# A change to a kernel

A Trainium2 kernel in Tile. Each change is traced through the code before it is run; then its result is given, and at the end why.

## The inputs

From the reference program:

~~~python
D_MODEL = 1024
BATCH = 1
SEQ = 512
DEPTH = 1
D_MIX = D_MODEL
CONV_W = D_MIX // 4
LRU_W = (D_MIX - CONV_W) // 2
GLA_V = D_MIX - CONV_W - LRU_W
CONV_K = 31
LRU_CONV_K = 4
LRU_BLOCKS = 6
LRU_BW = LRU_W // LRU_BLOCKS
LRU_C = 8.0
GLA_HEADS = 4
GLA_DV = GLA_V // GLA_HEADS
GLA_DK = GLA_DV // 2
GLA_RANK = 16
GLA_TAU = 16.0
GLA_CHUNK = 64
IN_WIDTH = 2 * CONV_W + 2 * LRU_W + 2 * GLA_HEADS * GLA_DK + GLA_V + GLA_RANK + GLA_V
N_GROUPS = 4
EXPERTS_PER_GROUP = 4
TOP_K = 2
D_EXPERT = D_MODEL // 2
EPS = 1e-6
kernel_name = "hybrid_conv_rglru_gla_hmoe_adaln"
~~~

The reference program's inputs, by name, type and shape:

~~~text
x: float32 [1, 512, 1024]
c: float32 [1, 1024]
w_ada: float32 [1, 1024, 6144]
b_ada: float32 [1, 6144]
g_mix: float32 [1, 1024]
w_in: float32 [1, 1024, 2448]
conv_dw_w: float32 [1, 31, 256]
conv_dw_b: float32 [1, 256]
conv_ln_g: float32 [1, 256]
conv_ln_b: float32 [1, 256]
lru_conv_w: float32 [1, 4, 384]
lru_conv_b: float32 [1, 384]
lru_w_a: float32 [1, 6, 64, 64]
lru_b_a: float32 [1, 384]
lru_w_i: float32 [1, 6, 64, 64]
lru_b_i: float32 [1, 384]
lru_lam: float32 [1, 384]
gla_w_gate: float32 [1, 16, 192]
gla_b_gate: float32 [1, 192]
gla_norm_g: float32 [1, 384]
w_out: float32 [1, 1024, 1024]
g_ffn: float32 [1, 1024]
w_route_group: float32 [1, 1024, 4]
b_route_group: float32 [1, 4]
w_route_expert: float32 [1, 4, 1024, 4]
b_route_expert: float32 [1, 4, 4]
w_gate: float32 [1, 4, 4, 1024, 512]
w_up: float32 [1, 4, 4, 1024, 512]
w_down: float32 [1, 4, 4, 512, 1024]
g_final: float32 [1024]
~~~

## The kernel

This version passes the check below. Parts that the changes do not touch are left out, as marked.

~~~python
from contextlib import ExitStack
import concourse.bass as bass
import concourse.tile as tile
from concourse import mybir
from concourse.masks import make_identity
from concourse._compat import with_exitstack
F32 = mybir.dt.float32
F32R = mybir.dt.float32r
BF16 = mybir.dt.bfloat16
U32 = mybir.dt.uint32
AF = mybir.ActivationFunctionType
ALU = mybir.AluOpType
AX = mybir.AxisListType
PSUM = bass.MemoryType.PSUM
P = 128
D = 1024
T = 512
NT = T // P
KD = D // P
NE = 16
DE = 512
KE = DE // P
EPS = 1e-6
CHUNK = 64
NCH = T // CHUNK
NH = 4
DK = 48
DV = 96
TAU = 16.0
CONV_K = 31
PADIDX = 4096.0
AHEAD = 3
HELD = 13
# ... lines 34 to 41 left out
):
# ... lines 43 to 51 left out
    h2_dram = nc.dram_tensor("h2_rows", (T, D), F32, kind="Internal").ap()
    xo_dram = nc.dram_tensor("xo_rows", (T, D), F32, kind="Internal").ap()
    mod_dram = nc.dram_tensor("mod_rows", (4, D), F32, kind="Internal").ap()
    const = ctx.enter_context(tc.tile_pool(name="const", bufs=1))
    psum = ctx.enter_context(tc.tile_pool(name="psum", bufs=1, space=PSUM))
    def pbank(tag, bufs, name):
        return psum.tile([P, 512], F32, tag=tag, bufs=bufs, name=name)
    def big(name):
        return pbank("pz", 6, name)
    def small(name):
        return pbank("ps", 2, name)
    def mm3(ps, lh, ll, rh, rl, start, stop):
        nc.tensor.matmul(ps, lh, rh, start=start, stop=False)
        nc.tensor.matmul(ps, lh, rl, start=False, stop=False)
        nc.tensor.matmul(ps, ll, rh, start=False, stop=stop)
    def split(hi, lo, src):
        nc.scalar.copy(hi, src)
        return nc.vector.tensor_tensor(lo, src, hi.bitcast(F32), ALU.subtract)
    ident = const.tile([P, P], F32, name="ident")
    make_identity(nc, ident)
    ones = const.tile([P, P], F32, name="ones")
    nc.vector.memset(ones, 1.0)
    zeros = const.tile([P, 7 * 16], F32, name="zeros")
    nc.vector.memset(zeros, 0.0)
    mhalf = const.tile([P, 4], F32, name="mhalf")
    nc.vector.memset(mhalf, -0.5)
    posm = const.tile([P, NT, NE], F32, name="posm")
    wtab = const.tile([P, NT, NE, 3], BF16, name="wtab")
    ptab = const.tile([P, NT, 2], BF16, name="ptab")
    iota1 = const.tile([P, P], F32, name="iota1")
    neg = const.tile([P, 4], F32, name="neg")
    utri = const.tile([P, P], BF16, name="utri")
    onesb = const.tile([P, P], BF16, name="onesb")
    sidx = const.tile([P, NE], U32, name="sidx")
    swt = const.tile([P, NE], F32, name="swt")
    ltok = const.tile([P, 2], F32, name="ltok")
    cntmax = const.tile([1, 1], mybir.dt.int32, name="cntmax")
    def rstd_of(dst, src, n):
        nc.vector.tensor_scalar(dst, src, 1.0 / n, EPS, ALU.mult, ALU.add)
        return nc.gpsimd.tensor_tensor(dst, dst, mhalf[:, 0:dst.shape[1]], ALU.pow)
    def onehot(pool, po, name):
        oh = pool.tile([P, NT, P], BF16, tag="ohs", name=f"ohs{name}")
        nc.vector.tensor_tensor(oh, iota1[:, None, :].broadcast_to((P, NT, P)),
                                po[:, :, None].broadcast_to((P, NT, P)), ALU.is_equal)
        return oh
    def slot_rows(hots, si, name):
        ptb = small(f"ptb{name}")
        for j, oh in enumerate(hots):
            for i in range(NT):
                for v in range(2):
                    nc.tensor.matmul(ptb[:, j:j + 1], oh[:, i, :], ptab[:, i, v:v + 1], start=(i + v == 0),
                                     stop=(i == NT - 1 and v == 1))
        return nc.vector.tensor_scalar(si, ptb[:, 0:len(hots)], PADIDX, None, ALU.add)
    def slot_weights(hots, tabs, sw, name):
        pwt = small(f"pwt{name}")
        for j, (oh, ta) in enumerate(zip(hots, tabs)):
            for i in range(NT):
                nc.tensor.matmul(pwt[:, j * 3:j * 3 + 3], oh[:, i, :], ta[:, i, :], start=(i == 0), stop=(i == NT - 1))
        nc.vector.tensor_reduce(sw, pwt[:, 0:3 * len(hots)].rearrange("p (e v) -> p e v", v=3), axis=AX.X, op=ALU.add)
    fs = ctx.enter_context(ExitStack())
    lts = ctx.enter_context(ExitStack())
    gs = ctx.enter_context(ExitStack())
    es = ctx.enter_context(ExitStack())
    ls_ = ctx.enter_context(ExitStack())
    rings = []
    def add_ring(n, name, side="right"):
        pool = ctx.enter_context(tc.tile_pool(name=name, bufs=n, side=side, reuse_waits="tile"))
        rings.extend([pool] * n)
        return pool
    front = fs.enter_context(tc.tile_pool(name="front", bufs=1))
    wrp = gs.enter_context(tc.tile_pool(name="wrp", bufs=4, side="right"))
    hp = gs.enter_context(tc.tile_pool(name="hp", bufs=1, side="right"))
    early = es.enter_context(tc.tile_pool(name="early", bufs=1, side="right"))
    cs = early.tile([P, KD], F32, name="cs")
    nc.sync.dma_start(cs, c[0].rearrange("(p k) -> p k", k=KD))
    xin = []
    for i in range(NT):
        t = early.tile([P, D], F32, name=f"xin{i}", tag="xin", bufs=4)
        nc.sync.dma_start(t, x[i * P:(i + 1) * P, :])
        xin.append(t)
    gmr = hp.tile([8, P], F32, name="gmr")
    nc.gpsimd.dma_start(gmr, g_mix[0].rearrange("(k p) -> k p", p=P))
    hth = hp.tile([P, KD, T], F32R, name="hth")
    htl = hp.tile([P, KD, T], F32R, name="htl")
    vt = hp.tile([P, P], F32, name="vt")
    a1 = hp.tile([P, KD], F32, name="a1")
    sh1 = hp.tile([P, KD], F32, name="sh1")
    ca32 = hp.tile([P, KD, 32], F32, name="ca32")
    ca = early.tile([P, KD], F32, name="ca")
    nc.scalar.activation(ca, cs, AF.Silu)
    nc.vector.tensor_copy(ca32, ca[:, :, None].broadcast_to((P, KD, 32)))
    pv = small("pv")
    nc.tensor.transpose(pv[:, :8], gmr, ident[:8, :8])
    gmix = hp.tile([P, KD], F32, name="gmix")
    nc.vector.tensor_copy(gmix, pv[:, :8])
    xT = early.tile([P, KD, T], F32, name="xT")
    ss = early.tile([P, NT], F32, name="ss")
    rs = early.tile([P, NT], F32, name="rs")
    def ada_load(c0, n):
        wa = early.tile([P, KD, 2, 256], F32, tag="wa", bufs=3, name=f"wa{c0}")
        for s in range(2):
            nc.sync.dma_start(wa[:, :, s, 0:n],
                              w_ada[:, s * D + c0:s * D + c0 + n].rearrange("(p k) n -> p k n", k=KD))
        brow = early.tile([1, 2, 256], F32, tag="brow", bufs=2, name=f"brow{c0}")
        nc.sync.dma_start(brow[:, :, 0:n],
                          b_ada[:, 0:2 * D].rearrange("o (s n) -> o s n", s=2)[:, :, c0:c0 + n])
        return c0, n, wa, brow
    def ada_first(c0, n, wa, brow):
        pa = small(f"paa{c0}")
        for k in range(0, KD, 2):
            for q in range(4):
                nc.tensor.matmul(pa[32 * q:32 * q + 32, 0:n], ca32[:, k + q % 2, :], wa[:, k + q % 2, q // 2, 0:n],
                                 start=(k == 0), stop=(k == KD - 2 and q % 2 == 1))
        for q in (0, 2):
            nc.tensor.matmul(pa[32 * q:32 * q + 32, 0:n], ones[0:1, 0:32], brow[0:1, q // 2, 0:n],
                             start=False, stop=True)
        sa = early.tile([P, 256], F32, tag="sa", bufs=2, name=f"sa{c0}")
        nc.scalar.copy(sa[:, 0:n], pa[:, 0:n])
        pt = small(f"pat{c0}")
        m = n // P
        for h in range(m):
            nc.tensor.transpose(pt[:, h * P:(h + 1) * P], sa[:, h * P:(h + 1) * P], ident)
        sb = early.tile([P, 2, 4], F32, tag="sb", bufs=2, name=f"sb{c0}")[:, 0:m, :]
        nc.vector.tensor_copy(sb, pt[:, 0:n].rearrange("p (h q r) -> p h q r", h=m, r=32)[:, :, :, 0])
        ks = slice(c0 // P, c0 // P + m)
        nc.vector.tensor_tensor(sh1[:, ks], sb[:, :, 0], sb[:, :, 1], ALU.add)
        nc.vector.tensor_tensor(a1[:, ks], sb[:, :, 2], sb[:, :, 3], ALU.add)
        nc.vector.scalar_tensor_tensor(a1[:, ks], a1[:, ks], 1.0, gmix[:, ks], ALU.add, ALU.mult)
    def h_chunks(c0, n):
        for k in range(c0 // P, (c0 + n) // P):
            hf = early.tile([P, T], F32, tag="hf", bufs=2, name=f"hf{k}")
            nc.vector.tensor_scalar(hf, xT[:, k, :], a1[:, k:k + 1], sh1[:, k:k + 1], ALU.mult, ALU.add)
            made = split(hth[:, k, :], htl[:, k, :], hf)
        return made
    ahead = [ada_load(0, 128)]
    for i in range(NT):
        junk = early.tile([P, D], BF16, tag="junk", bufs=1, name=f"junk{i}")
        nc.scalar.activation(junk, xin[i], AF.Square, accum_out=ss[:, i:i + 1])
        normed = rstd_of(rs[:, i:i + 1], ss[:, i:i + 1], D)
        nc.vector.tensor_scalar_mul(xin[i], xin[i], rs[:, i:i + 1])
        if i == NT - 1:
            ada_first(*ahead[0])
        for hf in range(2):
            pt = big(f"pxt{i}{hf}")
            for kk in range(4):
                k = hf * 4 + kk
                nc.tensor.transpose(pt[:, kk * P:(kk + 1) * P], xin[i][:, k * P:(k + 1) * P], ident)
            copy = nc.vector.tensor_copy if hf else nc.scalar.copy
            copy(xT[:, hf * 4:hf * 4 + 4, i * P:(i + 1) * P], pt.rearrange("p (k t) -> p k t", k=4))
    def load_cols(raw, w, kk, cols):
        off = 0
        for s, n in cols:
            nc.sync.dma_start(raw[:, :, off:off + n],
                              w[kk * 256:(kk + 1) * 256, s:s + n].rearrange("(k p) n -> p k n", p=P))
            off += n
    def split_heads(hi, lo, src, last):
        n = src.shape[1] // DK
        hv = hi.rearrange("p (h q) -> p h q", q=64)
        lv = lo.rearrange("p (h q) -> p h q", q=64)
        sv = src[:, 0:n * DK].rearrange("p (h q) -> p h q", q=DK)
        zv = zeros.rearrange("p (h q) -> p h q", q=16)
        z = 1 if last is not None else 0
        with tc.issue_after(normed.ins):
            nc.gpsimd.tensor_copy(hv[:, z:, DK:], zv[:, 0:n - z])
            nc.gpsimd.tensor_copy(lv[:, z:, DK:], zv[:, 0:n - z])
        split(hv[:, :, 0:DK], lv[:, :, 0:DK], sv)
        if last is not None:
            split(hv[:, 0, DK:], lv[:, 0, DK:], last)
    taps = []
    def steps(name, cols, n, units=(), ntap=0, padded=False):
        raw = None
        for kd in range(KD):
            if kd % 2 == 0:
                raw = wrp.tile([P, 2, 384], F32, tag="wr", bufs=3, name=f"raw_{name}{kd}")
                load_cols(raw, w_in, kd // 2, cols)
            hi = wrp.tile([P, 384], F32R, tag="wh", name=f"hi_{name}{kd}")
            lo = wrp.tile([P, 384], F32R, tag="wl", name=f"lo_{name}{kd}")
            if padded:
                split_heads(hi[:, :n], lo[:, :n], raw[:, kd % 2, 0:NH * DK], None)
            else:
                split(hi[:, :n], lo[:, :n], raw[:, kd % 2, :n])
            yield kd, hi, lo
            for u in units[len(units) * kd // KD:len(units) * (kd + 1) // KD]:
                u()
            for _ in range(ntap):
                if taps:
                    taps.pop(0)()
    def group_cm(name, cols, nt, **kw):
        ps = [big(f"pz_{name}{i}") for i in range(nt)]
        for kd, hi, lo in steps(name, cols, nt * P, **kw):
            for i in range(nt):
                mm3(ps[i], hi[:, i * P:(i + 1) * P], lo[:, i * P:(i + 1) * P],
                    hth[:, kd, :], htl[:, kd, :], kd == 0, kd == KD - 1)
        return ps
    def group_tm(name, cols, n, **kw):
        ps = [big(f"pz_{name}{i}") for i in range(NT)]
        for kd, hi, lo in steps(name, cols, n, **kw):
            for i in range(NT):
                mm3(ps[i][:, :n], hth[:, kd, i * P:(i + 1) * P], htl[:, kd, i * P:(i + 1) * P],
                    hi[:, :n], lo[:, :n], kd == 0, kd == KD - 1)
        return ps
    def load_first(kk):
        rc = early.tile([P, 2, 512], F32, tag="rc", bufs=2, name=f"rc{kk}")
        load_cols(rc, w_in, kk, [(0, 512)])
        rq = early.tile([P, 2, 208], F32, tag="rq", bufs=2, name=f"rq{kk}")
        load_cols(rq, w_in, kk, [(1280, NH * DK), (2048, 16)])
        return rc, rq
    pcv = [big(f"pz_cv{i}") for i in range(4)]
    pq = [big(f"pz_q{i}") for i in range(2)]
    made = h_chunks(0, 128)
    firsts = [load_first(0)]
    ahead.extend([ada_load(128, 128), ada_load(256, 256)])
    for kd in range(KD):
        if kd % 2 == 0:
            rc, rq = firsts.pop(0)
        hi = early.tile([P, 512], F32R, tag="ch", bufs=3, name=f"hi_cv{kd}")
        lo = early.tile([P, 512], F32R, tag="cl", bufs=3, name=f"lo_cv{kd}")
        hq = early.tile([P, 256], F32R, tag="qh", bufs=3, name=f"hi_q{kd}")
        lq = early.tile([P, 256], F32R, tag="ql", bufs=3, name=f"lo_q{kd}")
        with tc.issue_after(made.ins if kd else normed.ins):
            split(hi, lo, rc[:, kd % 2, :])
        with tc.issue_after(made.ins):
            split_heads(hq, lq, rq[:, kd % 2, 0:NH * DK], rq[:, kd % 2, NH * DK:])
        if kd == 0:
            ada_first(*ahead[1])
            h_chunks(128, 128)
        for i in range(4):
            mm3(pcv[i], hi[:, i * P:(i + 1) * P], lo[:, i * P:(i + 1) * P],
                hth[:, kd, :], htl[:, kd, :], kd == 0, kd == KD - 1)
        if kd in (1, 2, 4):
            n = kd // 2 + 2
            firsts.append(load_first(n - 1))
            if n < 4:
                ahead.append(ada_load(n * 256, 256))
            ada_first(*ahead[n])
            h_chunks(*ahead[n][:2])
        for i in range(2):
            mm3(pq[i], hq[:, i * P:(i + 1) * P], lq[:, i * P:(i + 1) * P],
                hth[:, kd, :], htl[:, kd, :], kd == 0, kd == KD - 1)
    vecs = hp.tile([P, P], F32, name="vecs")
    nc.vector.memset(vecs, 0.0)
    R_CW, R_CB, R_LG, R_LB = 0, 62, 64, 66
    R_LCW, R_LCB, R_BA, R_BI, R_LAM, R_GB = 68, 80, 83, 86, 89, 92
    nc.sync.dma_start(vecs[R_CW:R_CW + 62], conv_dw_w[0].rearrange("t (h p) -> (t h) p", p=P))
    nc.sync.dma_start(vecs[R_CB:R_CB + 2], conv_dw_b[0].rearrange("(k p) -> k p", p=P))
    nc.sync.dma_start(
        vecs[R_GB:R_GB + 2].rearrange("r (a q) -> r a q", q=64)[:, :, 0:DK],
        gla_b_gate[0].rearrange("(r a q) -> r a q", a=2, q=DK))
    for r, n, v in ((R_LG, 2, conv_ln_g), (R_LB, 2, conv_ln_b),
                    (R_LCB, 3, lru_conv_b), (R_BA, 3, lru_b_a), (R_BI, 3, lru_b_i), (R_LAM, 3, lru_lam)):
        nc.sync.dma_start(vecs[r:r + n], v[0].rearrange("(k p) -> k p", p=P))
    nc.sync.dma_start(vecs[R_LCW:R_LCW + 12], lru_conv_w[0].rearrange("t (h p) -> (t h) p", p=P))
    pv2 = small("pv2")
    nc.tensor.transpose(pv2[:, :94], vecs[:94, :], ident[:94, :94])
    nc.vector.tensor_copy(vt[:, :94], pv2[:, :94])
    gbn = hp.tile([P, 2], F32, name="gbn")
    nc.vector.tensor_scalar(gbn, vt[:, R_GB:R_GB + 2], -1.0, None, ALU.mult)
    wgp = hp.tile([P, 2 * P], F32, name="wgp")
    with tc.issue_after(normed.ins):
        nc.gpsimd.memset(wgp, 0.0)
    nc.sync.dma_start(wgp[48:64, :].rearrange("r (h q) -> r h q", q=64)[:, :, 0:DK],
                      gla_w_gate[0].rearrange("r (h q) -> r h q", q=DK))
    gnb = hp.tile([P, NH * DV], F32, name="gnb")
    bda = hp.tile([P, 3, P], F32, name="bda")
    bdi = hp.tile([P, 3, P], F32, name="bdi")
    with tc.issue_after(normed.ins):
        nc.gpsimd.memset(bda, 0.0)
        nc.gpsimd.memset(bdi, 0.0)
    for s in range(2):
        nc.sync.dma_start(bda[s * 64:s * 64 + 64, :, s * 64:s * 64 + 64],
                          lru_w_a[0].rearrange("(i s) a b -> s a i b", s=2)[s])
        nc.sync.dma_start(bdi[s * 64:s * 64 + 64, :, s * 64:s * 64 + 64],
                          lru_w_i[0].rearrange("(i s) a b -> s a i b", s=2)[s])
    io = early.tile([P, P], mybir.dt.int32, name="io")
    with tc.issue_after(normed.ins):
        nc.gpsimd.iota(io, pattern=[[1, P]], base=1, channel_multiplier=0)
        nc.gpsimd.tensor_copy(iota1, io)
        pio = early.tile([P, 1], mybir.dt.int32, name="pio")
        nc.gpsimd.iota(pio, pattern=[[0, 1]], base=0, channel_multiplier=1)
        tio = early.tile([P, NT], mybir.dt.int32, name="tio")
        nc.gpsimd.iota(tio, pattern=[[P, NT]], base=-int(PADIDX), channel_multiplier=0)
        nc.gpsimd.tensor_copy(ptab[:, :, 0], pio.broadcast_to((P, NT)))
        nc.gpsimd.tensor_copy(ptab[:, :, 1], tio)
        nc.gpsimd.tensor_scalar(neg, iota1[:, 0:4], 8.0, None, ALU.subtract)
        nc.gpsimd.memset(utri, 1.0)
        nc.gpsimd.affine_select(out=utri, in_=utri, pattern=[[1, P]], compare_op=ALU.is_ge, fill=0.0,
                                base=-1, channel_multiplier=-1)
        nc.gpsimd.memset(onesb, 1.0)
    es.close()
    mid = gs.enter_context(tc.tile_pool(name="mid", bufs=1, side="right", reuse_waits="tile"))
    tmp = gs.enter_context(tc.tile_pool(name="tmp", bufs=2, side="right", reuse_waits="tile"))
    gla = ls_.enter_context(tc.tile_pool(name="gla", bufs=1, side="right", reuse_waits="tile"))
    wbp = ls_.enter_context(tc.tile_pool(name="wbp", bufs=2, side="right", reuse_waits="tile"))
    def t512(name, tag="t", bufs=8):
        return tmp.tile([P, T], F32, tag=tag, bufs=bufs, name=name)
    pab = {}
    def ada_second(j, k):
        col = 2 * D + j * 2048
        if k == 0:
            pab[j] = big(f"pab{j}")
        wa = wbp.tile([P, 2048], F32, tag="wb", name=f"wb{j}{k}")
        nc.sync.dma_start(wa, w_ada[:, col:col + 2048].rearrange("(p k) n -> p k n", k=KD)[:, k, :])
        for q in range(4):
            nc.tensor.matmul(pab[j][32 * q:32 * q + 32, :], ca32[:, k, :], wa[:, q * 512:(q + 1) * 512],
                             start=(k == 0), stop=False)
        if k == KD - 1:
            brow = wbp.tile([1, 2048], F32, tag="wb", name=f"browb{j}")
            nc.sync.dma_start(brow, b_ada[:, col:col + 2048])
            for q in range(4):
                nc.tensor.matmul(pab[j][32 * q:32 * q + 32, :], ones[0:1, 0:32],
                                 brow[0:1, q * 512:(q + 1) * 512], start=False, stop=True)
            sa = wbp.tile([P, 512], F32, tag="wb", name=f"sab{j}")
            nc.scalar.copy(sa, pab[j])
            nc.sync.dma_start(mod_dram.rearrange("(j r) (h n) -> j (r h) n", j=2, h=2)[j], sa[0:P:32, :])
    def ada_units(js):
        return [lambda j=j, k=k: ada_second(j, k) for j, k in js]
    def mixed(*lists):
        keyed = [((n + 0.5) / len(l), m, u) for m, l in enumerate(lists) for n, u in enumerate(l)]
        return [u for _, _, u in sorted(keyed, key=lambda q: q[:2])]
    zq = [t512(f"zq{p}") for p in range(2)]
    for p in range(2):
        nc.scalar.copy(zq[p], pq[p])
    upad = mid.tile([P, 2, CONV_K - 1 + T], F32, name="upad")
    nc.vector.memset(upad[:, :, 0:CONV_K - 1], 0.0)
    cacc = mid.tile([P, 2, T], F32, name="cacc")
    for h in range(2):
        sg = t512(f"sg{h}")
        last_act = nc.scalar.activation(sg, pcv[2 + h], AF.Sigmoid)
        nc.vector.tensor_tensor(upad[:, h, CONV_K - 1:], pcv[h], sg, ALU.mult)
    def tap(h, t):
        r = R_CW + 2 * t + h
        w = vt[:, r:r + 1]
        if t == 0:
            nc.vector.tensor_scalar(cacc[:, h, :], upad[:, h, 0:T], w, vt[:, R_CB + h:R_CB + h + 1],
                                    ALU.mult, ALU.add)
        else:
            nc.vector.scalar_tensor_tensor(cacc[:, h, :], upad[:, h, t:t + T], w, cacc[:, h, :],
                                           ALU.mult, ALU.add)
    taps.extend([lambda h=h, t=t: tap(h, t) for t in range(CONV_K) for h in range(2)])
    scanm = gla.tile([P, T], F32, name="scanm")
    nc.gpsimd.memset(scanm, 1.0)
    nc.gpsimd.memset(scanm.rearrange("p (n c) -> p n c", c=CHUNK)[:, :, 0:1], 0.0)
    at = [gla.tile([P, T], F32, name=f"at{h}") for h in range(NH)]
    bt = [gla.tile([P, NCH, DV], F32, name=f"bt{h}") for h in range(NH)]
    kdt = [[gla.tile([P, NT, P], F32, name=f"kdt{p}{o}") for o in range(2)] for p in range(2)]
    dec = [gla.tile([P, NCH], F32, name=f"dec{p}") for p in range(2)]
    nb = [gla.tile([P, T], F32, name=f"nb{p}") for p in range(2)]
    df = [gla.tile([P, T], F32, name=f"df{p}") for p in range(2)]
    vs = gla.tile([P, NT, NH * DV], F32, name="vs")
    cmask = gla.tile([P, CHUNK], U32, name="cmask")
    cm32 = gla.tile([P, CHUNK], F32, name="cm32")
    nc.gpsimd.memset(cm32, 1.0)
    for hf in range(2):
        nc.gpsimd.affine_select(out=cm32[hf * 64:hf * 64 + 64, :], in_=cm32[hf * 64:hf * 64 + 64, :],
                                pattern=[[1, CHUNK]], compare_op=ALU.is_ge, fill=0.0, base=0,
                                channel_multiplier=-1)
    nc.gpsimd.tensor_copy(cmask, cm32)
    cl = mid.tile([P, 3], F32, name="cl")
    ncl = mid.tile([P, 3], F32, name="ncl")
    lam = vt[:, R_LAM:R_LAM + 3]
    sp = [mid.tile([P, 3], F32, name=f"sp{i}") for i in range(4)]
    ge, gm, cum = {}, {}, {}
    acts = [last_act]
    def act(out, in_, func, **kw):
        with tc.issue_after(acts[-1].ins):
            acts.append(nc.scalar.activation(out, in_, func, **kw))
    def gate1(p):
        pg = small(f"pg{p}")
        nc.tensor.matmul(pg, wgp[:, p * P:(p + 1) * P], zq[0], start=True, stop=True)
        ge[p] = t512(f"lge{p}")
        nc.scalar.activation(ge[p], pg, AF.Abs, bias=vt[:, R_GB + p:R_GB + p + 1])
        gm[p] = t512(f"lgm{p}")
        nc.scalar.activation(gm[p], pg, AF.Relu, bias=gbn[:, p:p + 1], scale=-1.0)
    def gate2(p):
        act(ge[p], ge[p], AF.Exp, scale=-1.0)
    def lam1():
        nc.scalar.activation(sp[0], lam, AF.Abs)
        act(sp[0], sp[0], AF.Exp, scale=-1.0)
        nc.vector.tensor_scalar(sp[1], sp[0], 1.0, None, ALU.add)
    def gate3(p):
        act(ge[p], ge[p], AF.Ln, bias=ones[:, 0:1])
    def lam2():
        act(sp[2], sp[1], AF.Ln)
        nc.vector.tensor_scalar(sp[1], sp[1], 1.0, None, ALU.subtract)
        nc.vector.tensor_scalar(sp[3], sp[1], 0.0, None, ALU.is_equal)
        nc.vector.tensor_tensor(sp[1], sp[1], sp[3], ALU.add)
        nc.vector.tensor_tensor(sp[2], sp[2], sp[3], ALU.add)
        nc.vector.reciprocal(sp[1], sp[1])
        nc.vector.tensor_tensor(sp[2], sp[2], sp[1], ALU.mult)
        nc.vector.tensor_tensor(sp[2], sp[2], sp[0], ALU.mult)
        nc.vector.tensor_scalar(sp[1], lam, -1.0, 0.0, ALU.mult, ALU.max)
        nc.vector.tensor_tensor(sp[2], sp[2], sp[1], ALU.add)
        nc.vector.tensor_scalar(cl, sp[2], -8.0, None, ALU.mult)
        nc.vector.tensor_scalar(ncl, sp[2], 8.0, None, ALU.mult)
    def gate4(p):
        nc.vector.scalar_tensor_tensor(gm[p], gm[p], -1.0, ge[p], ALU.mult, ALU.subtract)
        cum[p] = t512(f"cum{p}")
        nc.vector.tensor_tensor_scan(cum[p], scanm, gm[p], 0.0, ALU.mult, ALU.add)
    def gate5(p):
        eb = t512(f"eb{p}")
        act(eb, cum[p], AF.Exp, scale=1.0 / TAU)
        for a in range(2):
            r = slice(a * 64, a * 64 + 64)
            nc.vector.scalar_tensor_tensor(at[2 * p + a][r, :], zq[p][r, :], DK ** -0.5, eb[r, :],
                                           ALU.mult, ALU.mult)
    def gate6(p):
        cv = cum[p].rearrange("p (n c) -> p n c", c=CHUNK)
        act(dec[p], cv[:, :, CHUNK - 1], AF.Exp, scale=1.0 / TAU)
        act(nb[p], cum[p], AF.Exp, scale=-1.0 / TAU)
        nc.vector.tensor_tensor(df[p].rearrange("p (n c) -> p n c", c=CHUNK),
                                cv[:, :, CHUNK - 1:CHUNK].broadcast_to((P, NCH, CHUNK)), cv, ALU.subtract)
        act(df[p], df[p], AF.Exp, scale=1.0 / TAU)
    both = range(2)
    gates = [lambda p=p: gate1(p) for p in both] + [lambda p=p: gate2(p) for p in both] + [lam1] \
        + [lambda p=p: gate3(p) for p in both] + [lam2] \
        + [lambda p=p, g=g: g(p) for p in both for g in (gate4, gate5, gate6)]
    pz = group_cm("lx", [(512, 384)], 3, ntap=2, units=mixed(gates, ada_units([(0, k) for k in range(4)])))
    xps, xb = [], [gla.tile([P, T], F32, name=f"xb{i}") for i in range(3)]
    ra = [gla.tile([P, T], F32, name=f"ra{i}") for i in range(3)]
    th = [gla.tile([P, T], F32, name=f"th{i}") for i in range(3)]
    hl = [mid.tile([P, T], F32, name=f"hl{i}") for i in range(3)]
    for i in range(3):
        xp = tmp.tile([P, 3 + T], F32, tag="xp", bufs=3, name=f"xp{i}")
        nc.gpsimd.memset(xp[:, 0:3], 0.0)
        nc.scalar.copy(xp[:, 3:], pz[i])
        xps.append(xp)
    def lru_tap(i, t):
        r = R_LCW + 3 * t + i
        w = vt[:, r:r + 1]
        if t == 0:
            nc.vector.tensor_scalar(xb[i], xps[i][:, 0:T], w, vt[:, R_LCB + i:R_LCB + i + 1], ALU.mult, ALU.add)
        else:
            nc.vector.scalar_tensor_tensor(xb[i], xps[i][:, t:t + T], w, xb[i], ALU.mult, ALU.add)
    def lru_gates(i):
        pr = small(f"pr{i}")
        nc.tensor.matmul(pr, bda[:, i, :], xb[i], start=True, stop=True)
        act(ra[i], pr, AF.Sigmoid, bias=vt[:, R_BA + i:R_BA + i + 1])
        pi = small(f"pi{i}")
        nc.tensor.matmul(pi, bdi[:, i, :], xb[i], start=True, stop=True)
        ig = t512(f"ig{i}")
        act(ig, pi, AF.Sigmoid, bias=vt[:, R_BI + i:R_BI + i + 1])
        nc.vector.tensor_tensor(xb[i], ig, xb[i], ALU.mult)
# ... lines 494 to 498 left out
    for p in range(2):
        kin.append(t512(f"kin{p}"))
        nc.vector.tensor_tensor(kin[p], pz[p], nb[p], ALU.mult)
        nc.vector.tensor_tensor(df[p], pz[p], df[p], ALU.mult)
    def gla_k(p):
        pk = small(f"pk{p}")
        for i in range(NT):
            nc.tensor.transpose(pk[:, i * P:(i + 1) * P], df[p][:, i * P:(i + 1) * P], ident)
        for o in range(2):
            own, oth = slice(o * 64, o * 64 + 64), slice((1 - o) * 64, (1 - o) * 64 + 64)
            nc.scalar.copy(kdt[p][o][own], pk[own, :].rearrange("p (i c) -> p i c", c=P))
            nc.gpsimd.memset(kdt[p][o][oth], 0.0)
# ... lines 511 to 525 left out
    def lru_decay(i):
        act(th[i], ra[i], AF.Tanh, scale=ncl[:, i:i + 1])
        act(ra[i], ra[i], AF.Exp, scale=cl[:, i:i + 1])
        nc.scalar.activation(hl[i], ra[i], AF.Square)
        nc.vector.scalar_tensor_tensor(th[i], hl[i], 1.0, th[i], ALU.add, ALU.mult)
# ... lines 531 to 536 left out
    def gla_v(h):
        a = h % 2
        ro = slice((1 - a) * 64, (1 - a) * 64 + 64)
        for pp in range(2):
            nc.scalar.copy(bt[h][ro, pp::2, :], vs[pp * 64:pp * 64 + 64, :, h * DV:(h + 1) * DV])
        nc.gpsimd.memset(bt[h][a * 64:a * 64 + 64, 0, :], 0.0)
# ... lines 543 to 558 left out
    on = mid.tile([P, NT, NH * DV], F32, name="on")
    nc.sync.dma_start(gnb, gla_norm_g[0].rearrange("(o g) -> o g", o=1).broadcast_to((P, NH * DV)))
    def gla_out(i):
# ... lines 562 to 568 left out
        oss = tmp.tile([P, NH], F32, tag="oss", name=f"oss{i}")
# ... lines 570 to 575 left out
    def lru_scan(i):
        act(th[i], th[i], AF.Sqrt)
        nc.vector.tensor_tensor(xb[i], xb[i], th[i], ALU.mult)
        nc.vector.tensor_tensor_scan(hl[i], ra[i], xb[i], 0.0, ALU.mult, ALU.add)
# ... lines 580 to 588 left out
    modp = ctx.enter_context(tc.tile_pool(name="modp", bufs=4, reuse_waits="tile"))
    ring0 = add_ring(4, "ring0", side="left")
    mix = lts.enter_context(tc.tile_pool(name="mix", bufs=1, reuse_waits="tile"))
    mth = mix.tile([P, KD, T], F32R, name="mth")
    mtl = mix.tile([P, KD, T], F32R, name="mtl")
# ... lines 594 to 598 left out
    for kk in order:
        rawo[kk] = ring0.tile([P, 2, D], F32, tag="raw", name=f"raw_o{kk}")
        nc.sync.dma_start(rawo[kk], w_out[kk * 256:(kk + 1) * 256].rearrange("(k p) n -> p k n", p=P))
    def row_tile(name):
        return modp.tile([P, D], F32, tag="row", name=name)
    def bcast(dst, row):
        nc.sync.dma_start(dst, row.rearrange("(o n) -> o n", o=1).broadcast_to((P, D)))
    wr = front.tile([P, KD, 32], F32, name="wr")
    nc.gpsimd.memset(wr, 0.0)
    br = front.tile([1, 20], F32, name="br")
    gt1, a2, gffn, sh2 = (row_tile(n) for n in ("gt1", "a2", "gffn", "sh2"))
    sh2r = front.tile([KD, P], F32, name="sh2r")
    sh2c = front.tile([P, KD], F32, name="sh2c")
    lgc = front.tile([P, 20], F32, name="lgc")
# ... lines 613 to 625 left out
    def mod_logits():
        psh = small("psh")
        nc.tensor.transpose(psh[:, 0:KD], sh2r, ident[:KD, :KD])
        nc.vector.tensor_copy(sh2c, psh[:, 0:KD])
        plc = small("plc")
        for k in range(KD):
            nc.tensor.matmul(plc[0:1, 0:20], sh2c[:, k:k + 1], wr[:, k, 0:20], start=(k == 0), stop=(k == KD - 1))
        nc.vector.tensor_tensor(br, plc[0:1, 0:20], br, ALU.add)
        plb = small("plb")
        nc.tensor.matmul(plb[:, 0:20], ones[0:1, :], br, start=True, stop=True)
        nc.vector.tensor_copy(lgc, plb[:, 0:20])
    o256 = mid.tile([P, P], F32, name="o256")
    nc.gpsimd.memset(o256, 1.0 / 256.0)
    crs = mid.tile([P, NT], F32, name="crs")
    ln = {}
    def ln_mean():
        pm = small("pm")
        for h in range(2):
            nc.tensor.matmul(pm, o256, cacc[:, h, :], start=(h == 0), stop=(h == 1))
        for h in range(2):
            nc.vector.tensor_tensor(cacc[:, h, :], cacc[:, h, :], pm, ALU.subtract)
            ln[h] = t512(f"csq{h}")
            nc.scalar.activation(ln[h], cacc[:, h, :], AF.Square)
# ... lines 649 to 661 left out
    def ln_out(h):
        nc.vector.tensor_tensor(cacc[:, h, :], cacc[:, h, :], ln["r"], ALU.mult)
        cu = t512(f"cu{h}")
        act(cu, cacc[:, h, :], AF.Silu, scale=vt[:, R_LG + h:R_LG + h + 1],
            bias=vt[:, R_LB + h:R_LB + h + 1])
        split(mth[:, h, :], mtl[:, h, :], cu)
    def lru_out(i):
        nc.vector.tensor_tensor(ge[i], ge[i], hl[i], ALU.mult)
        split(mth[:, 2 + i, :], mtl[:, 2 + i, :], ge[i])
# ... lines 671 to 673 left out
    for i in range(NT):
        sog = tmp.tile([P, NH * DV], F32, tag="sog", bufs=2, name=f"sog{i}")
        act(sog, pz[i][:, :NH * DV], AF.Silu)
        nc.vector.tensor_tensor(on[:, i, :], on[:, i, :], sog, ALU.mult)
    def og_out(i):
        pt = small(f"pot{i}")
        for cch in range(3):
            nc.tensor.transpose(pt[:, cch * P:(cch + 1) * P], on[:, i, cch * P:(cch + 1) * P], ident)
        split(mth[:, 5:8, i * P:(i + 1) * P], mtl[:, 5:8, i * P:(i + 1) * P],
              pt[:, :3 * P].rearrange("p (k t) -> p k t", k=3))
    wop = lts.enter_context(tc.tile_pool(name="wop", bufs=3, reuse_waits="tile"))
    def w_half(pool, name, col, bufs):
        for kk in order:
            for k in range(2):
                hi = pool.tile([P, 512], F32R, tag="wh", bufs=bufs, name=f"hi_o{name}{kk}{k}")
                lo = pool.tile([P, 512], F32R, tag="wl", bufs=bufs, name=f"lo_o{name}{kk}{k}")
                split(hi, lo, rawo[kk][:, k, col:col + 512])
                yield kk * 2 + k, hi, lo
    ps0 = [big(f"py0{i}") for i in range(NT)]
    first, final = 2, KD - 1
    for n, (kd, hi, lo) in enumerate(w_half(wop, "0", 0, 3)):
# ... lines 695 to 700 left out
    late = lts.enter_context(tc.tile_pool(name="late", bufs=1, reuse_waits="tile"))
    xt = [late.tile([P, D], F32, name=f"xt{i}") for i in range(NT)]
# ... lines 703 to 705 left out
    def yres(i, half, ps):
        t = late.tile([P, 512], F32, tag="yr", bufs=1, name=f"yr{half}{i}")
        cs_ = slice(half * 512, half * 512 + 512)
        nc.vector.tensor_tensor(t, ps, gt1[:, cs_], ALU.mult)
        nc.vector.tensor_tensor(xt[i][:, cs_], xt[i][:, cs_], t, ALU.add)
    sel = late.tile([P, 20], F32, name="sel")
# ... lines 712 to 714 left out
    lg = front.tile([P, NT, 20], F32, name="lg")
    ss2 = late.tile([P, NT], F32, name="ss2")
    xas = [late.tile([P, D], F32, name=f"xa{i}") for i in range(NT)]
    pls = {}
    def route_half(i, hf):
# ... lines 720 to 726 left out
        h2t = late.tile([P, 4, P], F32, tag="h2t", bufs=2, name=f"h2t_{i}{hf}")
# ... lines 728 to 731 left out
        pls[i, hf] = late.tile([P, P], F32, tag=f"pls{hf}", bufs=1 if hf else NT, name=f"pls{i}{hf}")
        nc.scalar.copy(pls[i, hf], pl[:, 0:P])
    def project(tiles, units=()):
        py = {i: big(f"py1{i}") for i in tiles}
        units, held = list(units), []
        for n, step in enumerate(w_half(wop, f"1{tiles[0]}", 512, 3)):
            held.append(step)
            if KD - 3 <= n < KD - 1:
                continue
# ... lines 741 to 748 left out
    def route(i):
        route_half(i, 1)
        nc.sync.dma_start(xo_dram[i * P:(i + 1) * P, :], xt[i])
        junk = late.tile([P, D], BF16, tag="junk2", bufs=1, name=f"junk2{i}")
        nc.scalar.activation(junk, xt[i], AF.Square, accum_out=ss2[:, i:i + 1])
        rstd_of(ss2[:, i:i + 1], ss2[:, i:i + 1], D)
        pl2 = small(f"pl2{i}")
        for hf in range(2):
            nc.tensor.matmul(pl2[:, 0:20], pls[i, hf], sel, start=(hf == 0), stop=(hf == 1))
        nc.vector.scalar_tensor_tensor(lg[:, i, :], pl2[:, 0:20], ss2[:, i:i + 1], lgc, ALU.mult, ALU.add)
    def rows(i):
        xa = xas[i]
        nc.vector.scalar_tensor_tensor(xa, xa, ss2[:, i:i + 1], sh2, ALU.mult, ALU.add)
        nc.sync.dma_start(h2_dram[i * P:(i + 1) * P, :], xa)
    for i in range(NT):
        yres(i, 0, ps0[i])
    py = project((0, 1))
    for i in range(2):
        yres(i, 1, py[i])
    py = project((2, 3), [lambda i=i: [route_half(n, 0) for n in (i, i + 1)] for i in (0, 2)]
                 + [lambda i=i: route(i) for i in (0, 1)])
# ... lines 770 to 786 left out
    mw = ctx.enter_context(tc.tile_pool(name="mw", bufs=3, reuse_waits="tile"))
    hpool = ctx.enter_context(tc.tile_pool(name="hot", bufs=4, reuse_waits="tile"))
    rts = ctx.enter_context(ExitStack())
    def scatter(y, si):
        nc.gpsimd.indirect_dma_start(out=xo_dram, out_offset=bass.IndirectOffsetOnAxis(ap=si, axis=0),
                                     in_=y, in_offset=None, bounds_check=T - 1, oob_is_err=False,
                                     compute_op=ALU.add)
    rt = rts.enter_context(tc.tile_pool(name="rt", bufs=1, reuse_waits="tile"))
    def r_(shape, name, dt=F32):
        return rt.tile(shape, dt, name=name)
# ... lines 797 to 799 left out
        def wide(t):
            return t.unsqueeze(dims).broadcast_to(shape)
# ... lines 802 to 834 left out
    def gather(e):
        g = gat[e % 3]
        nc.gpsimd.indirect_dma_start(out=g, out_offset=None, in_=h2_dram,
                                     in_offset=bass.IndirectOffsetOnAxis(ap=sidx[:, e:e + 1], axis=0),
                                     bounds_check=T - 1, oob_is_err=False)
        return g
    hots, placed = [], []
    for e in range(2):
        hots.append(onehot(hpool, posm[:, :, e], f"{e}"))
        placed.append(slot_rows(hots[e:], sidx[:, e:e + 1], f"{e}"))
        gather(e)
    pc = small("pcnt")
# ... lines 847 to 878 left out
    def pair_onehot(e):
        pair_hots[e] = [onehot(hpool, posm[:, :, n], f"{n}") for n in (e, e + 1)]
    def pair_slots(e):
        hots = pair_hots.pop(e)
        slot_rows(hots, sidx[:, e:e + 2], f"{e}")
        slot_weights(hots, [wtab[:, :, n, :] for n in (e, e + 1)], swt[:, e:e + 2], f"{e}")
# ... lines 885 to 888 left out
    for e in range(NE + 1):
        for w, ex, k in ((w_gate, e, KD), (w_up, e, KD), (w_down, e - 1, KE)):
            if 0 <= ex < NE:
                chunks.extend((w[ex], k, s, f"{'gud'[(w_gate, w_up, w_down).index(w)]}{ex}{s}") for s in range(2))
    raws = {}
    nring = len(rings)
    loads = []
    def after(d, other):
        tc.add_manual_dep(d.ins, other.ins.name, mybir.DependencyInfo(
            mybir.DependencyClass.Sync, mybir.DependencyReason.DATA), reason="few at a time")
    def load_chunk(i, *first):
        if i >= len(chunks):
            return
        src, k, s, name = chunks[i]
        raw = rings[i % nring].tile([P, k // 2, 4096 // k], F32, tag="raw", name=f"raw_{name}")
        d = nc.sync.dma_start(raw, src.rearrange("(k p) n -> p k n", p=P)[:, s * (k // 2):(s + 1) * (k // 2), :])
        if len(loads) >= AHEAD:
            after(d, loads[-AHEAD])
        for other in first:
            after(d, other)
        loads.append(d)
        raws[i] = raw
    for i in range(HELD):
# ... lines 912 to 914 left out
    def split_quarter(i, s):
# ... lines 916 to 921 left out
        hi = mw.tile([P, k // 4, 4096 // k], F32R, tag="mh", name=f"mh_{chunks[i][3]}{s}")
        lo = mw.tile([P, k // 4, 4096 // k], F32R, tag="ml", name=f"ml_{chunks[i][3]}{s}")
# ... lines 924 to 931 left out
    with tc.If(most > P):
        with tc.tile_pool(name="ov", bufs=1) as ov:
            with tc.For_i(0, NE, 1) as e:
                pe_ = ov.tile([P, NT], F32, name="ov_pos")
                te = ov.tile([P, NT, 3], BF16, name="ov_tab")
                nc.vector.tensor_copy(pe_, posm[:, :, bass.ds(e, 1)].rearrange("p i e -> p (i e)"))
                nc.vector.tensor_copy(te, wtab[:, :, bass.ds(e, 1), :].rearrange("p i e v -> p (i e) v"))
                def weights(w, k, name):
                    t = ov.tile([P, k, 4096 // k], F32, tag="ov_w", name=name)
                    nc.sync.dma_start(t, w[bass.ds(e, 1)].rearrange("e (k p) n -> p (e k) n", p=P))
                    return t
                for b in range(1, NT):
                    nc.vector.tensor_scalar(pe_, pe_, float(P), None, ALU.subtract)
                    si = ov.tile([P, 1], U32, tag="ov_si", name=f"ov_si{b}")
                    sw = ov.tile([P, 1], F32, tag="ov_sw", name=f"ov_sw{b}")
# ... lines 947 to 949 left out
                    g = ov.tile([P, D], F32, tag="ov_g", name=f"ov_g{b}")
# ... lines 951 to 954 left out
                    gx = ov.tile([P, KD, P], F32, tag="ov_x", name=f"ov_x{b}")
# ... lines 956 to 966 left out
                    sa = ov.tile([P, DE], F32, tag="ov_sa", name=f"ov_sa{b}")
                    nc.scalar.activation(sa, pa, AF.Silu)
                    hid = ov.tile([P, KE, P], F32, tag="ov_hid", name=f"ov_hid{b}")
# ... lines 970 to 973 left out
                    ht = ov.tile([P, KE, P], F32, tag="ov_ht", name=f"ov_ht{b}")
                    nc.vector.tensor_copy(ht, pt.rearrange("p (k t) -> p k t", k=KE))
                    y = ov.tile([P, D], F32, tag="ov_y", name=f"ov_y{b}")
# ... lines 977 to 985 left out
    with ExitStack() as ms:
        me = ms.enter_context(tc.tile_pool(name="me", bufs=2, reuse_waits="tile"))
        used, shared = [0], [None]
        def quarters():
            for _ in range(2):
                with tc.issue_after(warmed.ins):
                    pair = [split_quarter(used[0], s) for s in range(2)]
                yield from pair
                used[0] += 1
        def xtrans(e, g):
            xh = me.tile([P, KD, P], F32R, tag="xh", name=f"xh{e}")
            xl = me.tile([P, KD, P], F32R, tag="xl", name=f"xl{e}")
            for hf in range(2):
                pt = small(f"pgt{e}{hf}")
                for kk in range(4):
                    k = hf * 4 + kk
                    nc.tensor.transpose(pt[:, kk * P:(kk + 1) * P], g[:, k * P:(k + 1) * P], ident)
                split(xh[:, hf * 4:hf * 4 + 4, :], xl[:, hf * 4:hf * 4 + 4, :],
                                pt.rearrange("p (k t) -> p k t", k=4))
            return xh, xl
        def proj(ps, xs, name):
            xh, xl = xs
            for s, (hi, lo) in enumerate(quarters()):
                for kk in range(2):
                    k = s * 2 + kk
                    mm3(ps, xh[:, k, :], xl[:, k, :], hi[:, kk, :], lo[:, kk, :], k == 0, k == KD - 1)
        def hid_t(e, hid):
            pt = small(f"pht{e}")
            for k in range(KE):
                nc.tensor.transpose(pt[:, k * P:(k + 1) * P], hid[:, k, :], ident)
            pt = pt.rearrange("p (k t) -> p k t", k=KE)
            hh = me.tile([P, KE - 1, P], F32R, tag="hh", bufs=2, name=f"hh{e}")
            hlo = me.tile([P, KE - 1, P], F32R, tag="hlo", bufs=1, name=f"hlo{e}")
            shared[0] = nc.scalar.copy(hh, pt[:, 0:KE - 1, :])
            nc.vector.tensor_tensor(hlo, pt[:, 0:KE - 1, :], hh.bitcast(F32), ALU.subtract)
            ht = me.tile([P, P], F32, tag="ht", bufs=1, name=f"ht{e}")
            nc.scalar.copy(ht, pt[:, KE - 1, :])
            return hh, hlo, ht
# ... lines 1024 to 1026 left out
            def half(k, hi, lo, hf):
                cols = slice(hf * 512, hf * 512 + 512)
                if lo is None:
                    nc.tensor.matmul(ps[hf], ht, hi[:, 0, cols], start=False, stop=True)
                else:
                    mm3(ps[hf], hh[:, k, :], hlo[:, k, :], hi[:, 0, cols], lo[:, 0, cols], k == 0, False)
# ... lines 1033 to 1042 left out
        def whole(e, hs):
            *_, ps = down(e, hs)
            load_chunk(used[0] - 1 + nring)
            scatter(scaled(e, ps), sidx[:, e:e + 1])
        def scaled(e, ps):
            y = me.tile([P, D], F32, tag="ye", bufs=3, name=f"ye{e}")
            for hf in range(2):
                cols = slice(hf * 512, hf * 512 + 512)
                nc.vector.tensor_tensor(y[:, cols], ps[hf], gt2[:, cols], ALU.mult)
            return y
        warm = me.tile([P, 1], F32, tag="s3", name="warm")
# ... lines 1054 to 1058 left out
        for e in range(NE):
# ... lines 1060 to 1078 left out
            sa = me.tile([P, DE], F32, tag="sact", bufs=1, name=f"sact{e}")
            nc.scalar.activation(sa, pa, AF.Silu)
            prev = me.tile([P, KE, P], F32, tag="hid", bufs=1, name=f"hid{e}")
# ... lines 1082 to 1084 left out
        def slot(dt, name):
            free[0] += 1
            return rings[(free[0] - 1) % nring].tile([P, 2, D], dt, tag="raw", name=name)
        nc.vector.tensor_copy(ltok, sidx[:, NE - 2:NE])
        def onehot_back(e, dt, tag):
            oh = me.tile([P, T], dt, tag=tag, name=f"oht{e}")
            for i in range(NT):
                nc.vector.tensor_scalar(oh[:, i * P:(i + 1) * P], iota1, float(i * P - 1),
                                        ltok[:, e - NE + 2:e - NE + 3], ALU.add, ALU.is_equal)
            return oh
# ... lines 1095 to 1102 left out
        def in_parts(name):
            return slot(F32R, name)
        def part(t, y, hf):
            cols = slice(hf * 512, hf * 512 + 512)
            split(t[:, 0, cols], t[:, 1, cols], y[:, cols])
# ... lines 1108 to 1111 left out
        for i in range(NT):
            xo.append(slot(F32, f"xo{i}"))
            nc.sync.dma_start(xo[i][:, 0, :], xo_dram[i * P:(i + 1) * P, :])
        gfin = slot(F32, "gfin")[:, 0, :]
        bcast(gfin, g_final)
        pf = {}
        def back(i, hf, oh, t, start):
            if start:
                pf[i, hf] = (small if hf and i < 2 else big)(f"pf{i}{hf}")
            for n in range(2):
                nc.tensor.matmul(pf[i, hf], oh[:, i * P:(i + 1) * P], t[:, n, hf * 512:hf * 512 + 512],
                                 start=(start and n == 0), stop=(not start and n == 1))
        y15 = me.tile([P, D], F32, tag="ye", bufs=3, name="ye15")
        sq = me.tile([P, NT, 2], F32, tag="s3", name="sq")
        rn = me.tile([P, NT], F32, tag="rn", bufs=1, name="rn")
        def half15(hf, ps):
            cols = slice(hf * 512, hf * 512 + 512)
            nc.vector.tensor_tensor(y15[:, cols], ps, gt2[:, cols], ALU.mult)
            part(p15, y15, hf)
        def back_add(i, hf):
            back(i, hf, oh15, p15, False)
            cols = slice(hf * 512, hf * 512 + 512)
            xi = xo[i][:, 0, cols]
            nc.vector.tensor_tensor(xi, xi, pf[i, hf], ALU.add)
            nc.scalar.activation(xo[i][:, 1, cols], xi, AF.Square, scale=D ** -0.5, accum_out=sq[:, i, hf:hf + 1])
        def norm(i):
            r = rn[:, i:i + 1]
            nc.vector.scalar_tensor_tensor(r, sq[:, i, 1:2], EPS, sq[:, i, 0:1], ALU.add, ALU.add)
            nc.gpsimd.tensor_tensor(r, r, mhalf[:, 0:1], ALU.pow)
        def finish(i):
            for cols in ((slice(0, 512), slice(512, D)) if i == NT - 1 else (slice(0, D),)):
                nc.vector.scalar_tensor_tensor(xo[i][:, 1, cols], xo[i][:, 0, cols], rn[:, i:i + 1], gfin[:, cols],
                                               ALU.mult, ALU.mult)
                nc.sync.dma_start(out[i * P:(i + 1) * P, cols], xo[i][:, 1, cols])
# ... lines 1146 to 1165 left out
_INS = [
# ... lines 1167 to 1171 left out
_OUTS = [((1, 512, 1024), "float32")]
def kernel(**inputs):
# ... lines 1174 to 1180 left out
    for name in _INS:
        a = _np.ascontiguousarray(inputs[name])
        arrays[f"in_{name}_dram"] = a
        args.append(nc.dram_tensor(f"in_{name}_dram", a.shape, _mybir.dt.from_np(a.dtype), kind="ExternalInput").ap())
    for i, (shape, dtype) in enumerate(_OUTS):
        dt = _mybir.dt.from_np(_np.dtype(dtype))
        args.append(nc.dram_tensor(f"out_{i}_dram", shape, dt, kind="ExternalOutput").ap())
# ... lines 1188 to 1192 left out
~~~

## The check

Each version is built for the chip and then run in the instruction-level simulator with its race detector on. The run must end, and the outputs must be finite and agree with the reference within bounds. A version can fail by a data race, a semaphore race, a deadlock, NaN or inf, wrong values, a read of memory that it has not written, or a refusal by the build. The simulator fills memory that was never written with NaN and refuses most reads of bytes that still belong to an earlier tile. Tile gives a tile its slot at its first write; tiles of one tag take their slots in the order in which the code first writes them, while other ready work may be reordered; a deadlock over slots is found when the kernel is built. The race detector takes semaphore waits and drains, with what follows from them, as order. Queue order serves between TensorE's matmuls and transposes, except in the row-tile case below; on another engine it does not order a compute instruction's write after an earlier compute instruction's read, whatever the distance. It also counts as data races, when nothing orders them, two engines on one PSUM bank and 32-partition quadrant, reads included; two matmuls from different row tiles of one tiling mode into one bank and quadrant; and two Pool instructions in which different Q7 cores both read or both write the same 16 partitions, the cores being counted from each operand's start partition. A wait on an engine's compute instruction covers its earlier compute instructions. Most reads of SBUF or PSUM bytes last written under another tensor's name are refused, padding included.

## Change 1, to the kernel above

~~~diff
--- before.py
+++ after.py
@@ -260,7 +260,7 @@
     pq = [big(f"pz_q{i}") for i in range(2)]
     made = h_chunks(0, 128)
     firsts = [load_first(0)]
-    ahead.extend([ada_load(128, 128), ada_load(256, 256)])
+    ahead.extend([ada_load(c0, P) for c0 in (128, 256, 384)])
     for kd in range(KD):
         if kd % 2 == 0:
             rc, rq = firsts.pop(0)
@@ -279,15 +279,18 @@
             mm3(pcv[i], hi[:, i * P:(i + 1) * P], lo[:, i * P:(i + 1) * P],
                 hth[:, kd, :], htl[:, kd, :], kd == 0, kd == KD - 1)
         if kd in (1, 2, 4):
-            n = kd // 2 + 2
-            firsts.append(load_first(n - 1))
-            if n < 4:
-                ahead.append(ada_load(n * 256, 256))
+            n = kd // 2 + 3
+            firsts.append(load_first(n - 2))
+            if n < 5:
+                ahead.append(ada_load((n - 2) * 256, 256))
             ada_first(*ahead[n])
             h_chunks(*ahead[n][:2])
         for i in range(2):
             mm3(pq[i], hq[:, i * P:(i + 1) * P], lq[:, i * P:(i + 1) * P],
                 hth[:, kd, :], htl[:, kd, :], kd == 0, kd == KD - 1)
+        if kd == 0:
+            ada_first(*ahead[2])
+            h_chunks(256, 128)
     vecs = hp.tile([P, P], F32, name="vecs")
     nc.vector.memset(vecs, 0.0)
     R_CW, R_CB, R_LG, R_LB = 0, 62, 64, 66
~~~

### Trace

1. The diff, hunk by hunk.
 - Hunk 1: `ahead.extend([ada_load(c0, P) for c0 in (128, 256, 384)])` replaces loads (128,128) and (256,256). It touches tags `wa` (bufs=3) and `brow` (bufs=2) and sync-queue DMAs.
 - Hunk 2a: in `kd in (1, 2, 4)`, `n = kd // 2 + 3`, `load_first(n - 2)`, `n < 5` and `ada_load((n - 2) * 256, 256)`. It touches the indices of `ahead` and `firsts` and tags `rc`, `rq`, `wa`, `brow`.
 - Hunk 2b: after the `pq` matmuls, `if kd == 0:` runs `ada_first(*ahead[2])` and `h_chunks(256, 128)`. It touches PSUM tag `ps`, tags `sa`, `sb`, `hf`, and column 2 of `a1`, `sh1`, `hth`, `htl`.

2. Contents of `ahead`. It starts as `[ada_load(0, 128)]`. After hunk 1, indices 0 to 3 hold (0,128), (128,128), (256,128), (384,128).
 - kd=0 consumes index 1, then index 2 at the end of the trip.
 - kd=1: n=0+3=3. `ada_load(512, 256)` becomes index 4; `ada_first(*ahead[3])` takes (384,128); `h_chunks(384, 128)` covers k=3.
 - kd=2: n=4. `ada_load(768, 256)` becomes index 5; `ahead[4]` is (512,256), covering k=4,5.
 - kd=4: n=5. `n < 5` is false; `ahead[5]` is (768,256), covering k=6,7.
 Column starts 0, 128, 256, 384, 512, 768 with those widths cover 1024 columns once each.

3. Is every chunk of `hth`/`htl` written, in code order, before its matmul? Chunk 0 is made before the loop, and chunk 1 inside kd=0 before `mm3` of kd=0. Chunk 2 comes at the end of kd=0, before kd=2. Chunk 3 comes in kd=1, before kd=3. Chunks 4 and 5 come in kd=2, and 6 and 7 in kd=4, before kd=6. Dependencies are recorded as instructions are traced, so each reader follows its writer.

4. `firsts`: `load_first(n - 2)` gives kk=1, 2, 3 at kd=1, 2, 4. Pops occur at kd=0 (kk=0), 2 (kk=1), 4 (kk=2) and 6 (kk=3). At kd=4 the pop at the top takes kk=2, appended at kd=2. The list is never empty at a pop. Slots of `rc` (2): kk=2 reuses kk=0, whose readers are the splits of kd=0 and 1, both earlier in code. kk=3, loaded in kd=4, reuses kk=1, read in kd=2 and 3. The order and numbers match the old code.

5. Slots of `wa`, three of them. wa0, wa128 and wa256 take the three slots. wa384 needs wa0, whose only readers are the matmuls of `ada_first(*ahead[0])` in the `i == NT - 1` trip, earlier in code. wa512 takes wa128's slot (read in kd=0), and wa768 takes wa256's, read at the end of kd=0. Nothing here asks for a slot whose reader lies later in the code.

6. Slots of `brow`, two of them. brow0 and brow128 fill them; brow256 takes brow0's. brow384 then needs brow128's slot, but the readers of brow128 are the `for q in (0, 2)` matmuls of `ada_first(*ahead[1])`, which come later, in kd=0. Is this a deadlock over slots? The write is an SP-queue DMA, the last statement of `ada_load(384, P)`. For a cycle, `ada_first(*ahead[1])` would have to need that DMA or something behind it on the sync queue.

7. What `ada_first(*ahead[1])` needs: `ca32`, `ones`, wa128 and brow128, whose DMAs precede brow384; a `ps` bank; then `sa`, `sb`, `ident`, `gmix`. `gmr` comes by a gpsimd DMA. The first matmuls need no `h_chunks` result. The work before it in kd=0 is the splits of `rc`/`rq`, loaded by `load_first(0)` ahead of `ahead.extend`. The `issue_after` edges go to `normed` and `made`, the latter from `h_chunks(0, 128)`, which needs only `a1`/`sh1` column 0 and `xT`. None reaches brow384. The PE queue up to that point holds the transposes and `ada_first(0)`; no instruction there reads brow384 either.

8. Does the sync queue suffer if brow384 sits at its head? Behind it stand `load_first(1)`, wa512 and so on, first needed at kd=2 and beyond. PE reaches brow128's reads without them, the slot frees, and the DMA proceeds. If the scheduler instead puts other ready work first, the result is the same. brow512 needs brow256, read at the end of kd=0, and brow768 needs brow384, read in kd=1 before kd=2. The question of step 6 closes without a cycle; the cost is time.

9. The `ps` bank for the added `ada_first`. First-write order is pv, paa0, pat0, paa128, pat128, paa256, pat256, paa384, and so on, on two banks. paa256 takes paa128's bank after `nc.scalar.copy(sa[:, 0:n], pa[:, 0:n])`; pat256 takes pat128's after the `sb` copy. Both readers are earlier in code. The six `pz` banks hold `pcv` and `pq` throughout and are not asked for again here.

10. Could interleaving the added matmuls with open `pcv`/`pq` groups clear their bits? The Trainium skill's PSUM page says a `first_mm` clears only the bank containing the output, on the quadrants written. `pa` lies in another bank than the eight-step groups. Inside `pa`, each q writes its own 32-partition quadrant with its own start at k=0, and the brow matmul adds on quadrants 0 and 2 only. Those flags do not depend on n.

11. Width 128 through `ada_first`: m=1; `sa[:, 0:128]` is written and transposed, `pt[:, 0:128]` written and read, `sb` sliced to `0:1`. `ks` is slice(2,3) for 256 and slice(3,4) for 384. `sh1[:, ks]` is [P,1], as is `sb[:, :, 0]`. No unwritten padding is read. The wa DMA fills `wa[:, :, s, 0:128]`, and the matmul reads `0:n` with n=128.

12. `sa` and `sb` (2 each): sa256 follows the transposes of sa0, and sb256 follows the DVE adds on sb0. `hf` (2): hf2 reuses hf0 after its split. `hf0` is read by ACT and DVE, and the slot release carries both. No new engine or operand kind appears; splitting 256 into two 128 calls adds only repeats.

13. `h_chunks(256, 128)` discards its return, so `made` still names the last low-half subtract of chunk 0, and later `issue_after(made.ins)` edges point backwards. Names wa384, brow384, paa384, pat384, sa384 and sb384 are new and unique; hf2 and hf3 appear once each. `c0` in the comprehension is local, and `P` is 128. No tag gains a buffer or size, so pool space is unchanged. All uses of `early` still precede `es.close()`.

14. Weighing. Indices, coverage and values agree with the old computation column by column. The riskiest new access is the brow384 DMA into brow128's slot, issued in code before that slot's last reads. It closes on `ada_first(*ahead[1])` in kd=0, which needs nothing from that DMA or from loads behind it. No fault on any schedule was found in the printed lines; the left-out functions are not touched. The forecast is a pass.

Verdict before the run: it passes the check (chance of passing: 93 in 100).

### Result

The version read memory that it had not written, or went out of bounds.

~~~text
RuntimeError: Attempt to read data for sbuf tensor hth_107 (id: 27) accessed memory that's uninitialized
~~~

## Trying a fix

The message says that a read of SBUF tensor `hth_107` (id 27), the tile `hth`, met bytes never written. In the changed loop `n = kd // 2 + 3` gives 3 at `kd` 1 and 4 at `kd` 2. So `ada_load((n - 2) * 256, 256)` loads starts 256 and 512, not the 512 and 768 of the old code. At `kd` 2, `ahead[4]` is (256, 256), and `h_chunks` makes chunks 2 and 3 again. At `kd` 4 the `mm3` on `hth[:, 4, :]` comes before `h_chunks(512, 256)` and reads unwritten bytes; chunks 6 and 7 are never made. The line that set it off is the start `(n - 2) * 256`. A repair has to supply starts 512 and 768, so `n - 1`. `load_first(n - 2)` gives 1, 2, 3 and is right.

~~~diff
--- before.py
+++ after.py
@@ -283,5 +283,5 @@
             firsts.append(load_first(n - 2))
             if n < 5:
-                ahead.append(ada_load((n - 2) * 256, 256))
+                ahead.append(ada_load((n - 1) * 256, 256))
             ada_first(*ahead[n])
             h_chunks(*ahead[n][:2])
~~~

With starts 512 and 768, chunks 4 and 5 are made at `kd` 2 and chunks 6 and 7 at `kd` 4, each before its `mm3`, and all 1024 columns are covered once. Tags, counts and space stay the same, and the build already accepted the early `brow384` load. `brow512` and `brow768` follow slots whose readers come earlier in code. The remaining risk is a second fault that the early stop hid; a pass is likely. Chance of passing: 93 in 100.

The patched version passed the check.

The run confirms that the start was the fault, and the check, with the race detector on, found no second fault behind it; the patched version was not run on a chip. The patch cures the fault by making the missing chunks. It adds no order and keeps the change whole: the split loads and the added work at the end of `kd` 0.

## Why change 1 failed

The check's rule decides it: bytes must be written before they are read. Before the change, `n = kd // 2 + 2` served both as the index into `ahead` and, times 256, as the load's start, so the two stayed in step.

By the code a chip would be harmed too (not run): the `pcv` groups would multiply stale SBUF bytes for three chunks, and every later group would do so for two.

The trace in hindsight. Step 2 went wrong: "`ada_load(512, 256)` becomes index 4" and "`ada_load(768, 256)` becomes index 5". The expression `(n - 2) * 256` was quoted in step 1 but not evaluated for each n. The claim "once each" is false for the failing version: columns 256 to 511 come twice, and 768 to 1023 not at all.

Step 3 inherits this in "Chunks 4 and 5 come in kd=2, and 6 and 7 in kd=4", and its "each reader follows its writer" is false for chunks 4, 6 and 7. Steps 5 and 8 name wa512, wa768, brow512 and brow768 where the failing version makes a second wa256 and brow256, then wa512 and brow512, and no load at 768. Step 13 is wrong that "hf2 and hf3 appear once each". Step 14 repeats the error in "Indices, coverage and values agree with the old computation column by column".

The deciding step that holds is step 4, on `firsts`. What steps 5 and 8 say of the slots of wa512, wa768, brow512 and brow768 fits the patched version.

To carry over. When a change shifts a loop's index base, evaluate every expression in that index for each trip, including load offsets, then check that each chunk read in a trip was produced by code standing before that read.
